# A change to a kernel

A Trainium2 kernel in Tile. Each change is traced through the code before it is run; then its result is given, and at the end why.

## The inputs

From the reference program:

~~~python
D_MODEL = 1024
BATCH = 1
SEQ = 2048
DEPTH = 1
D_A = D_MODEL
D_B = D_MODEL
D_MIX = D_A + D_B
N_GROUPS_A = 8
N_HEADS_B = 8
HEAD_DIM_B = D_B // N_HEADS_B
CHUNK = 128
SHORT_CONV = 3
FILTER_EMB = 33
FILTER_HIDDEN = 64
DECAY_TARGET = 1e-2
FAST_DECAY_PCT = 0.3
SLOW_DECAY_PCT = 1.5
D_IN = 4 * D_A + 3 * D_B
EPS = 1e-6
kernel_name = "hyena_gmlp_parallel_hybrid_block"
_drawn_inputs = setup_inputs
def setup_inputs(seed: int = 0) -> dict:
    key = jax.random.key(seed)
    ks = jax.random.split(key, 24)
    n = jax.random.normal
    f32 = jnp.float32
    return {
        "x": n(ks[0], (BATCH, SEQ, D_MODEL), f32),
        "pre_norm_w": 1.0 + 0.05 * n(ks[1], (D_MODEL,), f32),
        "w_in": n(ks[2], (D_MODEL, D_IN), f32) * D_MODEL ** -0.5,
        "conv_w": n(ks[3], (SHORT_CONV, 3 * D_A), f32) * SHORT_CONV ** -0.5,
        "conv_b": 0.01 * n(ks[4], (3 * D_A,), f32),
        "filt_w1": n(ks[5], (FILTER_EMB, FILTER_HIDDEN), f32) * FILTER_EMB ** -0.5,
        "filt_b1": 0.1 * n(ks[6], (FILTER_HIDDEN,), f32),
        "filt_freq1": 1.0 + 0.05 * n(ks[7], (FILTER_HIDDEN,), f32),
        "filt_w2": n(ks[8], (FILTER_HIDDEN, FILTER_HIDDEN), f32) * FILTER_HIDDEN ** -0.5,
        "filt_b2": 0.1 * n(ks[9], (FILTER_HIDDEN,), f32),
        "filt_freq2": 1.0 + 0.05 * n(ks[10], (FILTER_HIDDEN,), f32),
        "filt_w3": n(ks[11], (FILTER_HIDDEN, FILTER_HIDDEN), f32) * FILTER_HIDDEN ** -0.5,
        "filt_b3": 0.1 * n(ks[12], (FILTER_HIDDEN,), f32),
        "filt_freq3": 1.0 + 0.05 * n(ks[13], (FILTER_HIDDEN,), f32),
        "filt_w_out": n(ks[14], (FILTER_HIDDEN, 2 * D_A), f32) * FILTER_HIDDEN ** -0.5,
        "hyena_skip": 0.1 * n(ks[15], (D_A,), f32),
        "sgu_norm_w": 1.0 + 0.05 * n(ks[16], (D_B,), f32),
        "sgu_norm_b": 0.01 * n(ks[17], (D_B,), f32),
        "sgu_w": n(ks[18], (N_HEADS_B, CHUNK, CHUNK), f32) * CHUNK ** -0.5,
        "sgu_b": 1.0 + 0.05 * n(ks[19], (N_HEADS_B, CHUNK), f32),
        "w_out": n(ks[20], (D_MIX, D_MODEL), f32) * D_MIX ** -0.5,
        "post_norm_w": 1.0 + 0.05 * n(ks[21], (D_MODEL,), f32),
    }
def setup_inputs(seed=0):
    import zlib
    import numpy as np
    out = dict(_drawn_inputs(seed))
    spreads = {}
    factors = {'conv_b': 59.329,
     'filt_w1': 2.876,
     'filt_b1': 8.0,
     'filt_freq1': 8.0,
     'filt_w2': 2.987,
     'filt_b2': 8.0,
     'filt_freq2': 8.0,
     'filt_w3': 2.784,
     'filt_b3': 8.0,
     'filt_freq3': 34.555,
     'sgu_norm_b': 8.0}
    for name, (base, spread) in spreads.items():
        noise = np.random.default_rng([zlib.crc32(name.encode()), seed]).standard_normal(out[name].shape)
        drawn = base * np.exp(spread * noise) if base else spread * noise
        out[name] = __import__('jax').numpy.asarray(drawn.astype(out[name].dtype))
    for name, factor in factors.items():
        out[name] = (out[name] * factor).astype(out[name].dtype)
    return out
~~~

## The kernel

This version passes the check below. Parts that the changes do not touch are left out, as marked.

~~~python
from contextlib import ExitStack
import numpy as np
import concourse.bass as bass
from concourse import mybir
F32 = mybir.dt.float32
F32R = mybir.dt.float32r
AF = mybir.ActivationFunctionType
ALU = mybir.AluOpType
PSUM = bass.MemoryType.PSUM
DRAM = bass.MemoryType.DRAM
D = 1024
L = 2048
NJ = 16
# ... lines 14 to 20 left out
def _split(a):
    a = np.asarray(a, np.float64)
    m, e = np.frexp(a)
    hi = np.ldexp(np.rint(m * 4096.0) / 4096.0, e)
    return hi.astype(np.float32), (a - hi).astype(np.float32)
def _dft_tables():
# ... lines 27 to 29 left out
    slots = np.concatenate([np.arange(0, 128, 2), np.arange(1, 128, 2)]).reshape(32, 4)
    f1 = np.zeros((128, 32, 2, 4))
    g1 = np.zeros((32, 2, 4, 128))
    t2 = np.zeros((32, 2, 4, 16, 2, 4, 16))
# ... lines 34 to 60 left out
    f1 = np.stack(_split(ff), 1)
    g1 = g1.reshape(2, 128, 128).transpose(1, 0, 2) / n
    tv = np.stack([t2.reshape(32, 128, 128), v2.reshape(32, 128, 128)], 2)
# ... lines 64 to 66 left out
def _filter_tables():
# ... lines 68 to 75 left out
    deltas = np.abs(_linspace(lt / 1.5, lt / 0.3, D))
    dec = np.exp((-t * deltas[None, :]).astype(np.float64)).astype(f32)
    df = dec.reshape(128, NJ, D).transpose(1, 0, 2)
# ... lines 79 to 81 left out
def _consts():
    f1, ff, g1, tv = _dft_tables()
    z, dec = _filter_tables()
    sgn = np.ones((128, 2), np.float32)
    sgn[:64] = -1
    sgn[[0, 64], 1] = 0
# ... lines 88 to 94 stand in the diff
class TakeU(Take):
    def c11(self, A, s1):
        self.r1 = self.b.wide([128, 18, 64], "r1")
        self.b.add(self.r1[:, 1:9].rearrange("q j p -> q (j p)"), A, s1)
    def c22(self, C, u3):
        self.rv = self.b.wide([128, 18, 64], "rv")
        self.b.add(self.rv[:, 9:17].rearrange("q j p -> q (j p)"), C, u3)
    def c21(self, B):
        self.nc.scalar.copy(self.rv[:, 1:9].rearrange("q j p -> q (j p)"), B)
    def c12(self, C, u2):
        self.b.add(self.r1[:, 9:17].rearrange("q j p -> q (j p)"), C, u2)
        self.b.go(self.b.u_job(self.h, self.c, self.r1, self.rv))
class TakeG(Take):
    def c11(self, A, s1):
        self.r0 = self.b.wide([128, 18, 64], "r0")
        self.b.add(self.r0[:, 1:9].rearrange("q j p -> q (j p)"), A, s1)
# ... lines 111 to 120 left out
class TakeB(Take):
    def c11(self, A, s1):
        self.sg = self.b.wide([128, 1024], "sg")
        s = self.sg[:, :512]
        self.b.add(s, A, s1)
        self.nc.scalar.activation(s, s, AF.Silu)
    def c22(self, C, u3):
        self.ug = self.b.wide([128, 1024], "ug")
# ... lines 129 to 146 left out
class TakeV(Take):
    def put(self, vr, n):
        return vr[:, :, 8 * n:8 * n + 8].rearrange("d b j p -> d j b p")
    def view(self, v):
        return v.rearrange("d (j b p) -> d j b p", j=8, b=8)
    def c11(self, A, s1):
        self.v0 = self.b.wide([128, 8, NJ, 8], "v0")
        self.b.add(self.put(self.v0, 0), A, s1, self.view)
# ... lines 155 to 161 left out
        for n, vr in enumerate((self.v0, self.v1)):
            self.b.go(self.b.v_job(self.h, self.c + n, vr))
class Body:
    def __init__(self, tc, i, out):
        self.tc, self.nc, self.i, self.out = tc, tc.nc, i, out
        self.active, self.src, self.rate, self.acc, self.fp = [], iter(()), 0.0, 0.0, None
# ... lines 168 to 182 left out
        for n, _ in enumerate(fg):
# ... lines 184 to 188 left out
    def background(self, jobs, rate):
        self.src, self.rate = jobs, rate
# ... lines 191 to 195 left out
    def split(self, eng, raw, pool, tag, bufs, copy=None):
        hi = pool.tile(list(raw.shape), F32R, name="hi", tag=tag, bufs=bufs)
        (copy or self.nc.scalar.copy)(hi, raw)
        lo = pool.tile(list(raw.shape), F32R, name="lo", tag=tag, bufs=bufs)
        eng.tensor_tensor(lo, raw, hi.bitcast(F32), op=ALU.subtract)
        return hi, lo
    def mm3(self, ps, sh, sl, mh, ml, first=True, last=True, **kw):
        t = self.nc.tensor
        t.matmul(ps, sh, mh, start=first, stop=False, **kw)
        t.matmul(ps, sl, mh, start=False, stop=False, **kw)
        t.matmul(ps, sh, ml, start=False, stop=last, **kw)
    def bank(self, tag):
        return self.pp.tile([128, 512], F32, tag=tag, name=tag, bufs={"proj": 4, "a": 2, "b": 2}[tag])
    def f(self, name, dt=F32):
        return self.fp.tile([128, 512], dt, name=name, tag="f", bufs=self.nf)
    def ld(self, name):
        return self.fp.tile([128, 512], F32, name=name, tag="ld", bufs=self.nl)
    def wide(self, shape, name):
        return self.fp.tile(shape, F32, name=name, tag="wide", bufs=self.nw_)
    def fsplit(self, eng, raw):
        return self.split(eng, raw, self.fp, "f", self.nf)
    def build(self):
        with ExitStack() as st:
            self.pp = st.enter_context(self.pool("pp", space=PSUM))
            self.dp = st.enter_context(self.pool("dp", space=DRAM))
            self.cp = st.enter_context(self.pool("cp"))
# ... lines 222 to 228 stand in the diff
            self.VM = dram("VM", [8, 128, 8, 128])
            self.U0 = dram("U0", [8, 128, D])
# ... lines 231 to 237 stand in the diff
            U = lambda h: [(h, "U", c, 8 + c, 16 + c) for c in range(8)]
            G = lambda h: [(h, "G", c, c, 24 + c) for c in range(8)]
            B = lambda h: [(h, "B", c, 48 + c, 32 + c) for c in range(8)]
# ... lines 241 to 252 stand in the diff
                    self.nw_ = 3
                    with self.pool("mlp") as ml:
                        self.mlp(ml)
                    with self.pool("k1") as kp:
                        self.background(self.k1_jobs(kp), 1.4)
# ... lines 258 to 280 stand in the diff
            with self.pool("op") as op:
                self.out_phase(op)
    def load_consts(self):
        nc, i, cp = self.nc, self.i, self.cp
        self.rc = cp.tile([128, 8], F32, name="rc")
        self.ident = cp.tile([128, 128], F32, name="ident")
        nc.scalar.dma_start(self.ident, i["c_id"])
        self.ones = cp.tile([128, 128], F32, name="ones")
        nc.vector.memset(self.ones, 1.0)
        self.eps = cp.tile([128, 1], F32, name="eps")
        nc.vector.memset(self.eps, EPS)
        self.edge = cp.tile([128, 24, 2], F32, name="edge")
        self.gedge = cp.tile([128, 8], F32, name="gedge")
        self.fix = cp.tile([128, 24], F32, name="fix")
        nc.scalar.activation(self.rc[:, 0:1], self.eps, AF.Sqrt)
    def load_more(self):
        nc, i, cp = self.nc, self.i, self.cp
        self.sgn = cp.tile([128, 2], F32, name="sgn")
        nc.sync.dma_start(self.sgn, i["c_sgn"])
        self.cw = cp.tile([128, 24, 3], F32, name="cw")
        nc.sync.dma_start(self.cw, i["conv_w"])
        self.cb = cp.tile([128, 24], F32, name="cb")
        nc.sync.dma_start(self.cb, i["conv_b"])
        self.nw = cp.tile([128, 8], F32, name="nw")
        nc.sync.dma_start(self.nw, i["sgu_norm_w"])
        self.nb = cp.tile([128, 8], F32, name="nb")
# ... lines 307 to 333 stand in the diff
        ps = self.bank(tag)
        for k in range(4):
# ... lines 336 to 383 stand in the diff
        nc.sync.dma_start(pw, self.i["pre_norm_w"].partition_broadcast(128))
        for i in range(4):
# ... lines 386 to 405 stand in the diff
        nc.scalar.activation(sd, ss, AF.Sqrt, bias=self.eps, scale=1.0 / D)
        rs = pool.tile([128, 1], F32, name="rs", bufs=2)
        nc.vector.reciprocal(rs, sd)
        return rs
    def prep_begin(self, n):
        nc = self.nc
        if n >= len(self.order):
            return None
        h, kind, c, b1, b2 = self.order[n]
        raw = lambda: self.rp.tile([128, 2, 512], F32, name="wraw", tag="wraw", bufs=3)
        again = (kind, c) in self.seen
        self.seen.add((kind, c))
        w = [self.i["w_in"][b].rearrange("p (h k) c -> p h (k c)", h=2) for b in (b1, b2)]
        r1, r2 = raw(), raw()
# ... lines 420 to 426 stand in the diff
            eng.tensor_tensor(t, x, y, op=op)
            return t
        s1 = comb(nc.vector, r2[:, 0], r2[:, 1], ALU.add)
# ... lines 430 to 436 stand in the diff
        nc = self.nc
        key, src, again, units = rec
        u = len(units)
        w = self.wp.tile([128, 2, 512], F32R, name="wu", tag="wu", bufs=5)
# ... lines 441 to 453 stand in the diff
        self.nc.scalar.copy(s, ps)
        return s
    def add(self, out, ps, sn, view=lambda v: v):
        self.nc.vector.tensor_tensor(out, view(ps), view(sn), op=ALU.add)
    def product(self, x, w, u, ps, first=True, last=True):
        po = ps.rearrange("q (i t) -> q i t", i=4)
        for k in range(4):
            c = slice(k * 128, k * 128 + 128)
            self.mm3(po, w[u][:, 0, c], w[u][:, 1, c], x[u][:, 0, :, c], x[u][:, 1, :, c],
                     first and k == 0, k == 3, skip_group_check=True)
    def finish_pair(self, new):
        if self.prev is None:
            return
        x, w, take, B, C, u2 = self.prev
        self.prev = None
        self.product(x, w, 5, B, first=False)
# ... lines 470 to 472 left out
        self.product(x, w, 6, C, first=False)
# ... lines 474 to 481 left out
    def stream(self, pairs, new=None):
        for n in range(pairs):
            h, kind, c, b1, b2 = self.order[self.at]
            take = {"U": TakeU, "G": TakeG, "B": TakeB, "V": TakeV}[kind](self, h, c)
            key, _, _, w = self.next_w
            x, rec = dict(self.X), self.next_w
# ... lines 488 to 490 left out
            B = self.bank("proj")
            self.product(x, w, 0, B)
            s1 = self.snap(B, "s1")
            self.reload(change, 0)
            while len(w) < 7:
                self.prep_unit(rec)
            self.at += 1
# ... lines 498 to 511 stand in the diff
            C = self.bank("proj")
            self.product(x, w, 3, C)
            self.reload(change, 3)
            self.prep_unit(self.next_w)
            yield
            self.product(x, w, 4, B, first=False)
            u3 = self.snap(B, "s1")
            take.c22(C, u3)
            self.reload(change, 4)
            self.prep_unit(self.next_w)
            yield
            self.prev = (x, w, take, B, C, u2)
            if n == pairs - 1:
                yield from self.finish_pair(change)
    def mlp(self, mp):
# ... lines 527 to 555 left out
                k = mp.tile([128, 512], F32, name="kk", bufs=2)
# ... lines 557 to 565 left out
        for c in range(2):
# ... lines 567 to 569 left out
            for d, src in enumerate((t.rearrange("q (j p) -> q j p", j=4), rev)):
                hi = mp.tile([128, 4, 128], F32R, name="ghi", bufs=2)
                nc.scalar.copy(hi, src)
                lo = mp.tile([128, 4, 128], F32, name="glo", bufs=2)
                nc.vector.tensor_tensor(lo, src, hi.bitcast(F32), op=ALU.subtract)
                for r, part in enumerate((hi.bitcast(F32), lo)):
                    for h in range(2):
                        sl = part[64 * h:64 * h + 64]
                        j0 = 8 * h + 4 * c
                        rows = slice(64 * r, 64 * r + 64)
# ... lines 580 to 584 left out
                        if j0 == 0:
                            nc.sync.dma_start(self.GD[0, rows, 1, 1:128], sl[:, 3, 0:127])
                            nc.sync.dma_start(self.GD[0, rows, 1, 0:1], sl[:, 3, 0:1])
    def k1_jobs(self, kp):
        nc, i = self.nc, self.i
        for hf in range(2):
            cs = slice(hf * 512, hf * 512 + 512)
            st = {}
            yield self.k1_weights(kp, cs, st)
            for _ in range(2):
                yield iter(())
            for j in list(range(1, NJ)) + [0]:
                yield self.k1_job(kp, cs, st, j)
    def k1_weights(self, kp, cs, st):
        nc, i = self.nc, self.i
# ... lines 600 to 606 stand in the diff
            nc.gpsimd.memset(lo[64:128].bitcast(F32), 0.0)
            st["w"].append((hi, lo))
        st["l1"] = kp.tile([128, 2, 512], F32, name="l1")
        nc.gpsimd.memset(st["l1"], 0.0)
        yield
    def k1_job(self, kp, cs, st, j):
        nc = self.nc
        gd = kp.tile([128, 2, 128], F32R, name="gd", bufs=2)
        nc.gpsimd.dma_start(gd, self.GD[j])
        dd = kp.tile([128, 2, 512], F32, name="dd", bufs=2)
        nc.sync.dma_start(dd, self.i["c_dec"][j][:, :, cs])
        yield
        l1 = st["l1"]
        for d in range(2):
            wh, wl = st["w"][d]
            ps = self.bank("a")
# ... lines 623 to 635 stand in the diff
            for d in range(2):
                nc.tensor.matmul(ps, self.ones, l1[:, d], start=d == 0, stop=d == 1)
            le, ri = l1[0:1, 0], l1[0:1, 1]
            nc.vector.tensor_scalar(le, ps[0:1], EPS, None, op0=ALU.add)
            nc.vector.tensor_tensor(sk, sk, le, op=ALU.mult)
            nc.vector.reciprocal(ri, le)
            nc.sync.dma_start(self.RB[cs].rearrange("(o c) -> o c", o=1), ri)
            for d in range(2):
                nc.vector.tensor_tensor(s[d][0:1], s[d][0:1], sk, op=ALU.add)
        yield
# ... lines 646 to 654 stand in the diff
        nc.scalar.copy(raw[:, 0, 1:64], raw[:, 16, 0:63])
        nc.scalar.copy(raw[:, 17, 0:63], raw[:, 1, 1:64])
        nc.gpsimd.memset(raw[:, 17, 63:64], 0.0)
        if h == 0:
            nc.gpsimd.memset(raw[:, 0, 0:1], 0.0)
        else:
            nc.scalar.copy(raw[:, 0, 0:1], self.edge[:, blk, 0:1])
        v = t.rearrange("q (j p) -> q j p", p=64)
        nc.scalar.activation(v, raw[:, 1:17], AF.Identity, bias=self.cb[:, blk:blk + 1], scale=wv(1))
        nc.vector.scalar_tensor_tensor(v, raw[:, 0:16], wv(0), v, op0=ALU.mult, op1=ALU.add)
        nc.vector.scalar_tensor_tensor(v, raw[:, 2:18], wv(2), v, op0=ALU.mult, op1=ALU.add)
        if h == 0:
            nc.scalar.copy(self.edge[:, blk, 0:1], raw[:, 16, 63:64])
            nc.scalar.copy(self.edge[:, blk, 1:2], t[:, 1023:1024])
# ... lines 669 to 674 left out
    def u_job(self, h, c, r1, rv):
        nc = self.nc
        t1 = self.wide([128, 1024], "t1")
# ... lines 678 to 683 left out
        t2 = self.wide([128, 1024], "t2")
# ... lines 685 to 689 left out
        for n in range(2):
            sl = slice(n * 512, n * 512 + 512)
            v1, v2 = [t[:, sl].rearrange("q (j p) -> q j p", j=8) for t in (t1, t2)]
            nc.vector.tensor_tensor(us[n][:, :, 1], v1, v2, op=ALU.mult)
        nc.vector.tensor_tensor(us[1][:, 7, 0, 63:64], self.fix[:, 8 + c:9 + c], self.fix[:, 16 + c:17 + c], op=ALU.mult)
        yield
        self.go(self.staggered([self.u1_job(c, n, us[n // 2]) for n in range(4)]))
    def u1_job(self, c, n, ut):
        nc = self.nc
        ps = self.bank("a")
        for q in range(4):
            tok = ut[:, 4 * (n % 2) + q].rearrange("q h p -> q (h p)")
            nc.tensor.transpose(ps[:, q * 128:(q + 1) * 128], tok, self.ident)
        uh = self.f("uh", F32R)
        nc.scalar.copy(uh, ps)
# ... lines 705 to 716 stand in the diff
        self.conv(t, r0, c, h)
        rc = self.rc[:, c:c + 1]
        if h == 0:
            nc.vector.tensor_scalar(self.gedge[:, c:c + 1], sg[:, 1023:1024], rc, None, op0=ALU.mult)
        yield
        nc.vector.scalar_tensor_tensor(sg, sg, rc, t, op0=ALU.mult, op1=ALU.mult)
        nc.sync.dma_start(self.XG[:, :, c, 64 * h:64 * h + 64].rearrange("j q p -> q j p"), sg.rearrange("q (j p) -> q j p", j=NJ))
        if h:
            e = self.edge[:, c, 0:1]
            nc.vector.tensor_tensor(e, self.fix[:, c:c + 1], self.gedge[:, c:c + 1], op=ALU.mult)
# ... lines 727 to 735 stand in the diff
        nc.vector.scalar_tensor_tensor(bi, ps[:, :128], self.nb[:, hd:hd + 1], bi, op0=ALU.mult, op1=ALU.add)
        for n in range(2):
            self.go(self.mix_job(hd, n, vr, sw, bi))
            yield
        yield
# ... lines 741 to 750 stand in the diff
        for q in range(4):
            nc.tensor.transpose(ps[:, q * 128:q * 128 + 128], vr[:, 4 * n + q].rearrange("d j p -> d (j p)"), self.ident)
        bs = fp.tile([128, 4, 6], F32, name="bs", bufs=2)
        mv = fp.tile([128, 4, 2], F32, name="mv", bufs=2)
# ... lines 755 to 757 left out
        rs = fp.tile([128, 4], F32, name="rs", bufs=2)
        nc.scalar.activation(rs, mv[:, :, 1], AF.Sqrt, bias=self.eps)
        nc.vector.reciprocal(rs, rs)
        vn = self.f("vn")
        for q in range(4):
            sl = slice(q * 128, q * 128 + 128)
            nc.vector.tensor_scalar(vn[:, sl], ps[:, sl], mv[:, q, 0:1], rs[:, q:q + 1], op0=ALU.subtract, op1=ALU.mult)
        yield
        ps = self.bank("b")
        for q in range(4):
            sl = slice(q * 128, q * 128 + 128)
            nc.tensor.matmul(ps[:, sl], vn[:, sl], sw, start=True, stop=True)
        mx = vr[:, 4 * n:4 * n + 4].rearrange("d q j p -> d q (j p)")
        bv = bi.unsqueeze(1).broadcast_to((128, 4, 128))
        nc.vector.scalar_tensor_tensor(mx, ps.rearrange("d (q s) -> d q s", q=4), self.nw[:, hd:hd + 1], bv, op0=ALU.mult, op1=ALU.add)
    def gated(self, h, hd, n, vr, ug):
        uv = ug.rearrange("d (j b p) -> d j b p", j=8, b=8)
        self.nc.vector.tensor_tensor(uv, uv, vr[:, :, 8 * n:8 * n + 8].rearrange("d b j p -> d j b p"), op=ALU.mult)
# ... lines 776 to 840 stand in the diff
        for h in range(2):
            for j in range(NJ):
                yield self.inv_job(j, h)
    def inv_job(self, j, h):
# ... lines 845 to 861 stand in the diff
        ps = self.bank("a")
        for q in range(4):
            nc.tensor.transpose(ps[:, q * 128:q * 128 + 128], y[:, q * 128:q * 128 + 128], self.ident)
        nc.vector.tensor_tensor(xg, ps, xg, op=ALU.mult)
        nc.sync.dma_start(self.Y[j, :, 4 * h:4 * h + 4], xg.rearrange("q (c p) -> q c p", c=4))
    def load_wo(self, u):
        if u == 0:
            self.xh, self.xl = [], []
        if u % 2 == 0:
            self.xh.append(self.xp.tile([128, 4, D], F32R, name=f"wo{u}", tag=f"x{u}"))
            if u < 6:
                return
            lo = [self.wp.tile([128, D], F32R, name="wol", tag="wu", bufs=5) for _ in range(4)]
        else:
            t = self.xp.tile([128, 4, D], F32R, name=f"wo{u}", tag=f"x{u}")
            lo = [t[:, q] for q in range(4)]
        self.xl.append(lo)
        nc, n = self.nc, u // 2
        for q in range(4):
            c = 4 * n + q
            raw = self.wide([128, D], "wo_raw")
            nc.sync.dma_start(raw, self.i["w_out"][c * 128:(c + 1) * 128])
            nc.scalar.copy(self.xh[n][:, q], raw)
            nc.vector.tensor_tensor(lo[q], raw, self.xh[n][:, q].bitcast(F32), op=ALU.subtract)
    def out_mms(self, ps, h, r, hi, lo):
        sl = slice(h * 512, h * 512 + 512)
        for q in range(4):
# ... lines 889 to 907 stand in the diff
        for j in range(2):
            parts = self.first_tokens(j)
            self.banks[j] = [self.bank("proj" if j == 0 else "b") for _ in range(2)]
            for h, r in [(h, r) for h in range(2) for r in range(3)] + [(0, 3), (1, 3)]:
                self.out_mms(self.banks[j][h], h, r, *parts[r])
    def out_phase(self, op):
        nc, i = self.nc, self.i
        xv = i["x"].rearrange("(p j) d -> j p d", j=NJ)
        ov = self.out.rearrange("(p j) d -> j p d", j=NJ)
        pw = op.tile([128, D], F32, name="pw")
        nc.scalar.dma_start(pw, i["post_norm_w"].partition_broadcast(128))
        jk = op.tile([128, 512], F32, name="jk")
        z = lambda: op.tile([128, 512], F32, name="z", bufs=4)
        xt = lambda j: op.tile([128, D], F32, name=f"xt{j % 2}")
        q = lambda j: op.tile([128, 8, 128], F32R, name=f"q{j % 2}", bufs=4)
        ld = lambda: op.tile([128, 8, 128], F32, name="yraw", bufs=4)
        first = {"z": [z()], 0: [xt(0)], 3: [q(3)], 1: [xt(1)], 2: [q(2)], "ld": [ld()]}
        take = lambda key, make: first[key].pop() if first.get(key) else make()
        parts = {}
        def load(j):
            parts[j] = []
            for r in range(2):
                raw = take("ld", ld)
                nc.sync.dma_start(raw, self.Y[j, :, 8 * r:8 * r + 8])
                hi, lo = take(j, lambda: q(j)), q(j)
# ... lines 933 to 935 left out
        for j in range(NJ):
# ... lines 937 to 942 left out
            else:
                banks = [self.bank("proj") for _ in range(2)]
                for h in range(2):
                    for r in range(4):
                        hi, lo = parts[j][r // 2]
# ... lines 948 to 951 left out
            ss = op.tile([128, 2], F32, name="ss", bufs=2)
# ... lines 953 to 959 left out
            rs = self.rstd(op, ss[:, 0:1])
# ... lines 961 to 990 left out
~~~

## The check

Each version is built for the chip and then run in the instruction-level simulator with its race detector on. The run must end, and the outputs must be finite and agree with the reference within bounds. A version can fail by a data race, a semaphore race, a deadlock, NaN or inf, wrong values, a read of memory that it has not written, or a refusal by the build. The simulator fills memory that was never written with NaN and refuses most reads of bytes that still belong to an earlier tile. Tile gives a tile its slot at its first write; tiles of one tag take their slots in the order in which the code first writes them, while other ready work may be reordered; a deadlock over slots is found when the kernel is built.

## Change 1, to the kernel above

~~~diff
--- before.py
+++ after.py
@@ -88,7 +88,7 @@
     return {"c_f1": f1, "c_ff": ff, "c_g1": g1, "c_tv": tv, "c_z": z, "c_dec": dec, "c_sgn": sgn,
             "c_id": np.eye(128, dtype=np.float32)}
 UNITS = range(7)
-SPILL = (1, 3, 4, 6)
+SPILL = (2, 3, 4, 6)
 class Take:
     def __init__(self, body, h, c):
         self.b, self.nc, self.h, self.c = body, body.nc, h, c
@@ -222,7 +222,7 @@
             dram = lambda n, s, dt=F32: self.dp.tile(s, dt, name=n)
             self.AU = dram("AU", [256, NJ, D])
             self.AK = dram("AK", [256, NJ, D])
-            self.KF = dram("KF", [2, 32, 128, 512])
+            self.KF = [dram(n, [2, 32, 64, 512]) for n in ("KR", "KI")]
             self.BY = dram("BY", [256, NJ, D])
             self.XG = dram("XG", [NJ, 128, 8, 128])
             self.UG = dram("UG", [8, 128, D])
@@ -231,7 +231,7 @@
             self.Y = dram("Y", [NJ, 128, 16, 128])
             self.RB = dram("RB", [D])
             self.GD = dram("GD", [NJ, 128, 2, 128])
-            self.XS = dram("XS", [7, 128, 2, 4, 512])
+            self.XS = dram("XS", [7, 128, 4, 512])
             self.load_consts()
             self.xp = st.enter_context(self.pool("xp"))
             self.yq = {}
@@ -241,12 +241,11 @@
             V = lambda h: [(h, "V", c, 40 + c, 41 + c) for c in range(0, 8, 2)]
             GV = lambda h: [p for n in range(4) for p in G(h)[2 * n:2 * n + 2] + V(h)[n:n + 1]]
             self.order = B(0) + U(0) + GV(0) + U(1) + GV(1) + B(1)
-            self.at, self.prev = 0, None
+            self.at, self.prev, self.to_spill = 0, None, []
             self.WS = {p[1:3]: dram(f"WS{p[1]}{p[2]}", [len(SPILL), 128, 2, 512]) for p in self.order[:28]}
             self.seen = set()
             self.wp = st.enter_context(self.pool("wp"))
             with self.pool("rp") as self.rp:
-                self.next_w = self.prep_begin(0)
                 with self.pool("xs") as xs:
                     self.x_phase(xs)
                 with self.pool("sg") as self.fp:
@@ -258,23 +257,25 @@
                         self.run(self.stream(8))
                         self.rest()
                 with self.pool("fa") as self.fp:
-                    self.nw_, self.nf = 4, 5
+                    self.nw_, self.nf = 4, 8
                     self.background(self.x_jobs(1), 0.25)
                     self.run(self.stream(8))
                     self.rest()
                 self.nc.sync.dma_start(self.rc, self.RB.rearrange("(c q) -> q c", c=8))
                 with self.pool("fd") as self.fp:
-                    self.nw_, self.nf, self.nl = 5, 6, 5
-                    self.background(self.kfft_jobs(), 1.75)
+                    self.nw_, self.nf, self.nl = 5, 2, 3
+                    self.background(self.kfft_jobs(), 0.85)
                     self.run(self.stream(12, 1))
                     self.rest()
                 with self.pool("fb") as self.fp:
-                    self.nw_, self.nf = 5, 6
+                    self.nw_, self.nf = 4, 3
+                    self.f1 = self.fp.tile([128, 2, 2, 128], F32R, name="f1")
+                    self.nc.gpsimd.dma_start(self.f1, self.i["c_f1"])
                     self.run(self.stream(8))
                     self.drain()
                 with self.pool("fc") as self.fp:
-                    self.nw_, self.nf, self.nl = 4, 5, 4
-                    self.background(self.fft_jobs(), 1.5)
+                    self.nw_, self.nf, self.nl = 4, 4, 2
+                    self.background(self.fft_jobs(), 1.0)
                     self.run(self.stream(20, "wo"))
                     self.rest()
                     self.first_out()
@@ -307,27 +308,21 @@
         nc.sync.dma_start(self.nb, i["sgu_norm_b"])
         self.ff = cp.tile([128, 2, 128], F32, name="ff", tag="dft")
         nc.sync.dma_start(self.ff, i["c_ff"])
-        self.f1 = cp.tile([128, 2, 2, 128], F32R, name="f1")
-        nc.gpsimd.dma_start(self.f1, i["c_f1"])
     def x_tile(self, u):
         return self.xp.tile([128, 2, 4, 512], F32R, name=f"x{u}", tag=f"x{u}")
-    def x_load(self, xs, h, i, bufs):
+    def x_load(self, pool, h, i, c, bufs, eng=None):
         xv = self.i["x"].rearrange("(p j) d -> j p d", j=NJ)
-        out = []
-        for c in range(2):
-            xt = xs.tile([128, D], F32, name="xt", bufs=bufs)
-            for r in range(2):
-                self.nc.sync.dma_start(xt[64 * r:64 * r + 64], xv[8 * c + 2 * i + r, 64 * h:64 * h + 64])
-            out.append(xt)
-        return out
-    def x_norm(self, xs, xts, pw):
-        nc = self.nc
-        for xn in xts:
-            ss = xs.tile([128, 1], F32, name="ss", bufs=2)
-            jk = self.junk(xs)
-            nc.scalar.activation(jk, xn, AF.Square, accum_out=ss)
-            rs = self.rstd(xs, ss)
-            nc.vector.scalar_tensor_tensor(xn, xn, rs, pw, op0=ALU.mult, op1=ALU.mult)
+        xt = pool.tile([128, D], F32, name="xt", bufs=bufs)
+        for r in range(2):
+            (eng or self.nc.sync).dma_start(xt[64 * r:64 * r + 64], xv[8 * c + 2 * i + r, 64 * h:64 * h + 64])
+        return xt
+    def x_norm(self, xs, xn, pw):
+        nc = self.nc
+        ss = xs.tile([128, 1], F32, name="ss", bufs=2)
+        jk = self.junk(xs)
+        nc.scalar.activation(jk, xn, AF.Square, accum_out=ss)
+        rs = self.rstd(xs, ss)
+        nc.vector.scalar_tensor_tensor(xn, xn, rs, pw, op0=ALU.mult, op1=ALU.mult)
     def junk(self, xs):
         return self.wide([128, D], "jk") if xs is self.fp else xs.tile([128, D], F32, name="jk")
     def x_turn(self, xn, half, tag):
@@ -336,48 +331,57 @@
             o = (4 * half + k) * 128
             self.nc.tensor.transpose(ps[:, k * 128:(k + 1) * 128], xn[:, o:o + 128], self.ident)
         return ps
-    def x_factors(self, raw, put, xts):
+    def x_sums(self, raw, put, b11, b21, xt):
         nc = self.nc
         tt = nc.vector.tensor_tensor
-        b12 = self.x_turn(xts[1], 0, "a")
+        b12 = self.x_turn(xt, 0, "a")
         r12 = raw("r12")
         nc.scalar.copy(r12, b12)
-        b11 = self.x_turn(xts[0], 0, "b")
-        put(0, b11, nc.vector)
         t1 = raw("t1")
-        tt(t1, r12, b11, op=ALU.subtract)
-        b22 = self.x_turn(xts[1], 1, "a")
+        tt(t1, b12, b11, op=ALU.subtract)
+        b22 = self.x_last = self.x_turn(xt, 1, "b")
         t2 = raw("t2")
         tt(t2, b22, t1, op=ALU.subtract)
-        put(1, t2, nc.gpsimd)
-        b21 = self.x_turn(xts[0], 1, "b")
-        put(2, b21, nc.vector)
-        put(3, t1, nc.gpsimd)
+        put(2, t2)
+        put(3, t1)
         t3 = raw("t3")
         tt(t3, b22, r12, op=ALU.subtract)
-        put(4, t3, nc.gpsimd)
+        put(6, b22)
+        put(4, t3)
         t4 = raw("t4")
         tt(t4, b21, t2, op=ALU.subtract)
-        put(5, t4, nc.gpsimd)
-        put(6, b22, nc.vector)
+        put(5, t4)
     def x_phase(self, xs):
         nc = self.nc
         pw = xs.tile([128, D], F32, name="pw")
         self.X = {u: self.x_tile(u) for u in UNITS}
-        xts = []
-        for i in range(4):
-            xts.append(self.x_load(xs, 0, i, 6))
-            if i == 0:
-                nc.sync.dma_start(pw, self.i["pre_norm_w"].partition_broadcast(128))
+        xts = {}
+        for c in range(2):
+            for i in range(4):
+                xts[c, i] = self.x_load(xs, 0, i, c, 4, nc.scalar if i % 2 else nc.sync)
+                if (c, i) == (0, 0):
+                    nc.gpsimd.dma_start(pw, self.i["pre_norm_w"].partition_broadcast(128))
+                if (c, i) == (0, 3):
+                    self.next_w = self.prep_begin(0)
         self.load_more()
+        def put(u, src, i, eng):
+            hi, lo = self.X[u][:, 0, i], self.X[u][:, 1, i]
+            nc.scalar.copy(hi, src)
+            eng.tensor_tensor(lo, src, hi.bitcast(F32), op=ALU.subtract)
+        keep = {}
         for i in range(4):
             with self.tc.high_priority(30):
-                self.x_norm(xs, xts[i], pw)
-            def put(u, src, eng, i=i):
-                hi, lo = self.X[u][:, 0, i], self.X[u][:, 1, i]
-                nc.scalar.copy(hi, src)
-                eng.tensor_tensor(lo, src, hi.bitcast(F32), op=ALU.subtract)
-            self.x_factors(lambda n: xs.tile([128, 512], F32, name=n, tag="t", bufs=6), put, xts[i])
+                self.x_norm(xs, xts[0, i], pw)
+            for half in range(2):
+                ps = self.x_turn(xts[0, i], half, "ab"[half])
+                put(half, ps, i, nc.vector)
+                keep[half, i] = xs.tile([128, 512], F32, name=f"b{half}", tag="b", bufs=8)
+                nc.scalar.copy(keep[half, i], ps)
+        for i in range(4):
+            with self.tc.high_priority(30):
+                self.x_norm(xs, xts[1, i], pw)
+            raw = lambda n: xs.tile([128, 512], F32, name=n, tag="t", bufs=4)
+            self.x_sums(raw, lambda u, src: put(u, src, i, nc.vector if u == 6 else nc.gpsimd), keep[0, i], keep[1, i], xts[1, i])
     def x_jobs(self, h):
         nc, fp = self.nc, self.fp
         pw = fp.tile([128, D], F32, name="pw")
@@ -386,20 +390,33 @@
             yield self.x_job(h, i, pw)
     def x_job(self, h, i, pw):
         nc, fp = self.nc, self.fp
-        xts = self.x_load(fp, h, i, 2)
-        yield
-        yield
-        self.x_norm(fp, xts, pw)
-        yield
-        def put(u, src, eng):
-            st = fp.tile([128, 2, 512], F32R, name="xst", bufs=2)
-            nc.scalar.copy(st[:, 0], src)
-            eng.tensor_tensor(st[:, 1], src, st[:, 0].bitcast(F32), op=ALU.subtract)
-            nc.sync.dma_start(self.XS[u, :, :, i], st.bitcast(F32))
-        self.x_factors(self.f, put, xts)
+        xts = [self.x_load(fp, h, i, c, 2) for c in range(2)]
+        yield
+        yield
+        for c in range(2):
+            self.x_norm(fp, xts[c], pw)
+        yield
+        b = []
+        for half in range(2):
+            b.append(self.f("b"))
+            nc.scalar.copy(b[half], self.x_turn(xts[0], half, "ab"[half]))
+            nc.sync.dma_start(self.XS[half, :, i], b[half])
+        yield
+        def put(u, src):
+            if u == 6:
+                src = self.f("b22")
+                nc.scalar.copy(src, self.x_last)
+            nc.sync.dma_start(self.XS[u, :, i], src)
+        self.x_sums(self.f, put, b[0], b[1], xts[1])
     def load_x(self, u):
-        self.X[u] = self.x_tile(u)
-        self.nc.sync.dma_start(self.X[u].bitcast(F32), self.XS[u])
+        nc = self.nc
+        self.X[u] = t = self.x_tile(u)
+        nc.sync.dma_start(t[:, 1].bitcast(F32), self.XS[u])
+        for n in range(2):
+            hi, lo = t[:, 0, 2 * n:2 * n + 2], t[:, 1, 2 * n:2 * n + 2]
+            with self.tc.high_priority(30):
+                nc.scalar.copy(hi, lo.bitcast(F32))
+                nc.vector.tensor_tensor(lo, lo.bitcast(F32), hi.bitcast(F32), op=ALU.subtract)
     def rstd(self, pool, ss):
         nc = self.nc
         sd = pool.tile([128, 1], F32, name="sd", bufs=2)
@@ -420,7 +437,7 @@
         nc.sync.dma_start(r1, w[0])
         if again:
             nc.sync.dma_start(r2[:, 1], w[1][:, 1])
-            return (kind, c), {0: r1[:, 0], 2: r1[:, 1], 5: r2[:, 1]}, again, []
+            return (kind, c), {0: r1[:, 0], 1: r1[:, 1], 5: r2[:, 1]}, again, []
         nc.sync.dma_start(r2, w[1])
         def comb(eng, x, y, op):
             t = self.rp.tile([128, 512], F32, name="ws", tag="ws", bufs=3)
@@ -430,7 +447,7 @@
         s2 = comb(nc.vector, s1, r1[:, 0], ALU.subtract)
         s3 = comb(nc.gpsimd, r1[:, 0], r2[:, 0], ALU.subtract)
         late = lambda: comb(nc.gpsimd, r1[:, 1], s2, ALU.subtract)
-        return (kind, c), {0: r1[:, 0], 1: s2, 2: r1[:, 1], 3: s1, 4: s3, 5: r2[:, 1], 6: late}, again, []
+        return (kind, c), {0: r1[:, 0], 1: r1[:, 1], 2: s2, 3: s1, 4: s3, 5: r2[:, 1], 6: late}, again, []
     def prep_unit(self, rec):
         if rec is None or len(rec[3]) == 7:
             return
@@ -441,13 +458,16 @@
         if again and u in SPILL:
             nc.sync.dma_start(w.bitcast(F32), self.WS[key][SPILL.index(u)])
         else:
-            if u == 3 and not again:
+            if u == 4 and not again:
                 src[6] = src[6]()
             nc.scalar.copy(w[:, 0], src[u])
-            eng = nc.gpsimd if u in ((0, 2, 5) if again else (2, 5)) else nc.vector
+            eng = nc.gpsimd if u in ((0, 1, 5) if again else (1, 5)) else nc.vector
             eng.tensor_tensor(w[:, 1], src[u], w[:, 0].bitcast(F32), op=ALU.subtract)
-            if u in SPILL and not again:
-                nc.sync.dma_start(self.WS[key][SPILL.index(u)], w.bitcast(F32))
+        for spill in self.to_spill:
+            nc.sync.dma_start(*spill)
+        self.to_spill = []
+        if u in SPILL and not again:
+            self.to_spill = [(self.WS[key][SPILL.index(u)], w.bitcast(F32))]
         units.append(w)
     def snap(self, ps, tag):
         s = self.rp.tile([128, 512], F32, name="sn", tag=tag)
@@ -498,14 +518,14 @@
             self.next_w = self.prep_begin(self.at)
             yield
             yield from self.finish_pair(None)
-            self.product(x, w, 1, B, first=False)
-            u2 = self.snap(B, "s2")
+            A = self.bank("proj")
+            self.product(x, w, 1, A)
+            take.c11(A, s1)
             self.reload(change, 1)
             self.prep_unit(self.next_w)
             yield
-            A = self.bank("proj")
-            self.product(x, w, 2, A)
-            take.c11(A, s1)
+            self.product(x, w, 2, B, first=False)
+            u2 = self.snap(B, "s2")
             self.reload(change, 2)
             self.prep_unit(self.next_w)
             yield
@@ -600,7 +620,7 @@
         wo = i["filt_w_out"].rearrange("q (d c) -> q d c", d=2)[:, :, cs]
         st["w"] = []
         for d in range(2):
-            wr = kp.tile([128, 512], F32, name="wr", tag="kq", bufs=6)
+            wr = kp.tile([128, 512], F32, name="wr", tag="kq", bufs=4)
             for r in range(2):
                 nc.sync.dma_start(wr[64 * r:64 * r + 64], wo[:, d])
             hi, lo = self.split(nc.vector, wr, kp, "kw", 4)
@@ -623,13 +643,13 @@
             nc.tensor.matmul(ps, gd[:, d], wh, start=True, stop=False)
             nc.tensor.matmul(ps, gd[:, d], wl, start=False, stop=True)
             nc.vector.tensor_tensor(dd[:, d], ps, dd[:, d], op=ALU.mult)
-        s = [kp.tile([128, 512], F32, name="s", tag="kq", bufs=6) for _ in range(2)]
+        s = [kp.tile([128, 512], F32, name="s", tag="kq", bufs=4) for _ in range(2)]
         nc.vector.tensor_tensor(s[0], dd[:, 0], dd[:, 1], op=ALU.add)
         nc.vector.tensor_tensor(s[1], dd[:, 0], dd[:, 1], op=ALU.subtract)
         nc.scalar.activation(dd, dd, AF.Abs)
         nc.vector.tensor_tensor(l1, l1, dd, op=ALU.add)
         if j == 0:
-            sk = kp.tile([1, 512], F32, name="sk", tag="kq", bufs=6)
+            sk = kp.tile([1, 512], F32, name="sk", tag="kq", bufs=4)
             nc.sync.dma_start(sk, self.i["hyena_skip"][cs].rearrange("(o c) -> o c", o=1))
             yield
             ps = self.bank("a")
@@ -646,9 +666,9 @@
         for d in range(2):
             ps = self.bank("b")
             nc.tensor.matmul(ps, self.ff[:, d], s[d], start=True, stop=True)
-            ev = kp.tile([128, 512], F32, name="ev", tag="kq", bufs=6)
+            ev = kp.tile([128, 512], F32, name="ev", bufs=3)
             nc.scalar.copy(ev, ps)
-            nc.sync.dma_start(self.AK[128 * d:128 * d + 128, j, cs], ev)
+            nc.scalar.dma_start(self.AK[128 * d:128 * d + 128, j, cs], ev)
     def conv(self, t, raw, blk, h):
         nc = self.nc
         wv = lambda k: self.cw[:, blk, k:k + 1]
@@ -705,12 +725,13 @@
         ul = self.f("ul", F32R)
         nc.vector.tensor_tensor(ul, ps, uh.bitcast(F32), op=ALU.subtract)
         yield
+        ev = self.fp.tile([128, 2, 512], F32, name="ev", bufs=2)
         for d in range(2):
             ps = self.bank("b")
             self.mm3(ps, self.f1[:, 0, d], self.f1[:, 1, d], uh, ul)
-            ev = self.f("ev")
-            nc.scalar.copy(ev, ps)
-            nc.sync.dma_start(self.AU[128 * d:128 * d + 128, 4 * n:4 * n + 4, c * 128:c * 128 + 128], ev.rearrange("r (j c) -> r j c", j=4))
+            nc.scalar.copy(ev[:, d], ps)
+        for d in range(2):
+            nc.scalar.dma_start(self.AU[128 * d:128 * d + 128, 4 * n:4 * n + 4, c * 128:c * 128 + 128], ev[:, d].rearrange("r (j c) -> r j c", j=4))
     def g_job(self, h, c, r0, sg):
         nc = self.nc
         t = self.wide([128, 1024], "t")
@@ -727,9 +748,9 @@
             nc.sync.dma_start(self.XG[NJ - 1, :, c, 63:64], e)
     def v_job(self, h, hd, vr):
         nc, i, fp = self.nc, self.i, self.fp
-        sw = fp.tile([128, 128], F32, name="sw", bufs=2)
+        sw = fp.tile([128, 128], F32, name="sw", bufs=1)
         nc.sync.dma_start(sw, i["sgu_w"][hd])
-        bi = fp.tile([128, 128], F32, name="bi", bufs=2)
+        bi = fp.tile([128, 128], F32, name="bi", bufs=1)
         nc.sync.dma_start(bi, i["sgu_b"][hd].partition_broadcast(128))
         ps = self.bank("a")
         nc.tensor.matmul(ps[:, :128], self.ones, sw, start=True, stop=True)
@@ -741,10 +762,10 @@
         if h:
             nc.sync.dma_start(self.VM[hd], vr.rearrange("d b j p -> d b (j p)"))
             return
+        ug = self.two("ug")
+        nc.sync.dma_start(ug, self.UG[hd].rearrange("q (n c) -> q n c", n=2))
         for n in range(2):
-            ug = self.ld("ug")
-            nc.sync.dma_start(ug, self.UG[hd, :, n * 512:(n + 1) * 512])
-            self.gated(h, hd, n, vr, ug)
+            self.gated(h, hd, n, vr, ug[:, n])
     def mix_job(self, hd, n, vr, sw, bi):
         nc, fp = self.nc, self.fp
         ps = self.bank("a")
@@ -776,65 +797,78 @@
         self.nc.sync.dma_start(self.Y[8 * n:8 * n + 8, :, 8 + hd, 64 * h:64 * h + 64].rearrange("j d p -> d j p"), ug.rearrange("d (j p) -> d j p", j=8))
     def kfft_jobs(self):
         for hf in range(2):
-            for g in range(32):
+            for g in range(0, 32, 2):
                 yield self.kfft_job(g, hf)
+    def two(self, name, dt=F32):
+        return self.fp.tile([128, 2, 512], dt, name=name, tag="two", bufs=self.nl)
     def fft_raw(self, g, hf, src):
-        raw = self.ld("raw")
-        self.nc.sync.dma_start(raw, src[8 * g:8 * g + 8, :, hf * 512:hf * 512 + 512].rearrange("r j c -> (r j) c"))
+        raw = self.two("raw")
+        self.nc.sync.dma_start(raw, src[8 * g:8 * g + 16, :, hf * 512:hf * 512 + 512].rearrange("(g r) j c -> (r j) g c", g=2))
         return raw
     def kfft_job(self, g, hf):
         nc = self.nc
-        tv = self.fp.tile([128, 128], F32, name="tk", bufs=2)
-        nc.sync.dma_start(tv, self.i["c_tv"][g][:, 0])
+        tv = self.fp.tile([128, 2, 128], F32, name="tk", bufs=2)
+        nc.sync.dma_start(tv, self.i["c_tv"][g:g + 2, :, 0].rearrange("g q s -> q g s"))
         raw = self.fft_raw(g, hf, self.AK)
         yield
-        ps = self.bank("b")
-        nc.tensor.matmul(ps, tv, raw, start=True, stop=True)
-        ev = self.f("ev")
-        nc.scalar.copy(ev, ps)
-        nc.sync.dma_start(self.KF[hf, g], ev)
+        yield
+        ev = self.fp.tile([128, 2, 512], F32, name="ev", bufs=2)
+        for n in range(2):
+            ps = self.bank("b")
+            nc.tensor.matmul(ps, tv[:, n], raw[:, n], start=True, stop=True)
+            nc.scalar.copy(ev[:, n], ps)
+        for r in range(2):
+            nc.scalar.dma_start(self.KF[r][hf, g:g + 2].rearrange("g q c -> q g c"), ev[64 * r:64 * r + 64])
     def fft_jobs(self):
         self.back = [0, 0]
-        for g in range(32):
+        for g in range(0, 32, 2):
             yield self.fft_job(g, 0)
         v = self.inv_jobs()
-        for g in range(32):
+        for g in range(0, 32, 2):
             yield self.fft_job(g, 1)
-            if g > 6 and g % 2:
+            if g > 6:
                 yield next(v)
-        for _ in range(3):
+        for _ in range(4):
             yield next(v)
-        for _ in range(4):
-            yield iter(())
+        yield iter(())
         yield from v
     def fft_job(self, g, hf):
         nc = self.nc
-        tv = self.fp.tile([128, 2, 128], F32, name="tv", bufs=2)
-        nc.sync.dma_start(tv, self.i["c_tv"][g])
+        tv = []
+        for n in range(2):
+            tv.append(self.fp.tile([128, 2, 128], F32, name="tv", bufs=3))
+            nc.sync.dma_start(tv[n], self.i["c_tv"][g + n])
         raw = self.fft_raw(g, hf, self.AU)
         lo, up = slice(0, 64), slice(64, 128)
-        k = self.fp.tile([128, 2, 512], F32, name="k", bufs=2)
-        nc.sync.dma_start(k[lo, 0], self.KF[hf, g, lo])
-        nc.sync.dma_start(k[up, 0], self.KF[hf, g, lo])
-        nc.sync.dma_start(k[up, 1], self.KF[hf, g, up])
-        yield
-        u = self.bank("b")
-        nc.tensor.matmul(u, tv[:, 0], raw, start=True, stop=True)
-        a, b = self.f("pa"), self.f("pb")
-        nc.vector.tensor_tensor(a, u, k[:, 0], op=ALU.mult)
-        if g == 0:
-            nc.vector.tensor_tensor(a[64:65], u[64:65], k[64:65, 1], op=ALU.mult)
-        nc.vector.tensor_tensor(b[lo], u[up], k[up, 1], op=ALU.mult)
-        nc.vector.tensor_tensor(b[up], u[lo], k[up, 1], op=ALU.mult)
-        sc = self.sgn[:, 1:2] if g == 0 else self.sgn[:, 0:1]
-        nc.vector.scalar_tensor_tensor(a, b, sc, a, op0=ALU.mult, op1=ALU.add)
-        yield
-        ps = self.bank("b")
-        nc.tensor.matmul(ps, tv[:, 1], a, start=True, stop=True)
-        ev = self.f("ev")
-        nc.scalar.copy(ev, ps)
-        nc.sync.dma_start(self.BY[8 * g:8 * g + 8, :, hf * 512:hf * 512 + 512].rearrange("r j c -> (r j) c"), ev)
-        self.back[hf] += 1
+        kr = self.fp.tile([128, 2, 512], F32, name="kr", tag="kr", bufs=2)
+        ki = self.fp.tile([128, 512], F32, name="ki", bufs=2)
+        for rows in (lo, up):
+            nc.sync.dma_start(kr[rows], self.KF[0][hf, g:g + 2].rearrange("g q c -> q g c"))
+        nc.sync.dma_start(ki, self.KF[1][hf, g:g + 2].rearrange("g q c -> (g q) c"))
+        yield
+        prod = []
+        for n in range(2):
+            u = self.bank("b")
+            nc.tensor.matmul(u, tv[n][:, 0], raw[:, n], start=True, stop=True)
+            a, b = [self.rp.tile([128, 512], F32, name=m, tag="ws", bufs=3) for m in ("pa", "pb")]
+            k = ki[(lo, up)[n]]
+            nc.vector.tensor_tensor(a, u, kr[:, n], op=ALU.mult)
+            nc.vector.tensor_tensor(b[lo], u[up], k, op=ALU.mult)
+            nc.vector.tensor_tensor(b[up], u[lo], k, op=ALU.mult)
+            if g + n == 0:
+                nc.vector.tensor_tensor(a[64:65], u[64:65], k[0:1], op=ALU.mult)
+            sc = self.sgn[:, 1:2] if g + n == 0 else self.sgn[:, 0:1]
+            nc.vector.scalar_tensor_tensor(a, b, sc, a, op0=ALU.mult, op1=ALU.add)
+            prod.append(a)
+        yield
+        for n in range(2):
+            ps = self.bank("b")
+            nc.tensor.matmul(ps, tv[n][:, 1], prod[n], start=True, stop=True)
+            ev = self.f("ev")
+            nc.scalar.copy(ev, ps)
+            r = 8 * (g + n)
+            nc.scalar.dma_start(self.BY[r:r + 8, :, hf * 512:hf * 512 + 512].rearrange("r j c -> (r j) c"), ev)
+        self.back[hf] += 2
     def inv_jobs(self):
         self.g1 = self.cp.tile([128, 2, 128], F32, name="g1", tag="dft")
         self.nc.sync.dma_start(self.g1, self.i["c_g1"])
@@ -845,17 +879,14 @@
         nc, g1 = self.nc, self.g1
         assert self.back[h] == 32
         cs = slice(h * 512, h * 512 + 512)
-        raws = []
-        for d in range(2):
-            raw = self.ld("raw")
-            nc.sync.dma_start(raw, self.BY[128 * d:128 * d + 128, j, cs])
-            raws.append(raw)
-        yield
-        xg = self.ld("xg")
+        raw = self.two("raw")
+        nc.sync.dma_start(raw, self.BY[:, j, cs].rearrange("(d r) c -> r d c", d=2))
+        xg = self.f("xg")
         nc.sync.dma_start(xg.rearrange("q (c p) -> q c p", c=4), self.XG[j, :, 4 * h:4 * h + 4])
+        yield
         ps = self.bank("b")
         for d in range(2):
-            nc.tensor.matmul(ps, g1[:, d], raws[d], start=d == 0, stop=d == 1)
+            nc.tensor.matmul(ps, g1[:, d], raw[:, d], start=d == 0, stop=d == 1)
         y = self.f("y")
         nc.scalar.copy(y, ps)
         yield
@@ -889,19 +920,19 @@
             self.mm3(ps, hi[:, q], lo[:, q], self.xh[r][:, q, sl], self.xl[r][q][:, sl], r == 0 and q == 0, r == 3 and q == 3)
     def first_tokens(self, j):
         parts = []
-        for r in range(4):
-            raw = self.ld("yraw")
-            self.nc.sync.dma_start(raw.rearrange("q (c p) -> q c p", c=4), self.Y[j, :, 4 * r:4 * r + 4])
-            if j == 0 and r > 1:
-                hi, lo = self.fsplit(self.nc.vector, raw)
+        for s in range(2):
+            raw = self.two("yraw")
+            self.nc.sync.dma_start(raw.rearrange("q s (c p) -> q (s c) p", c=4), self.Y[j, :, 8 * s:8 * s + 8])
+            if j == 0 and s:
+                pair = [[self.f("yq", F32R) for _ in range(2)] for _ in range(2)]
             else:
-                if r % 2 == 0:
-                    tag, bufs = ("wide", self.nw_) if j else ("k", 2)
-                    pair = [self.fp.tile([128, 1024], F32R, name="yq", tag=tag, bufs=bufs) for _ in range(2)]
-                hi, lo = [x[:, r % 2 * 512:r % 2 * 512 + 512] for x in pair]
-                self.nc.scalar.copy(hi, raw)
-                self.nc.vector.tensor_tensor(lo, raw, hi.bitcast(F32), op=ALU.subtract)
-            parts.append([x.rearrange("q (c p) -> q c p", c=4) for x in (hi, lo)])
+                tag, bufs = ("wide", self.nw_) if j else ("kr", 2)
+                pair = [[t[:, 0], t[:, 1]] for t in [self.fp.tile([128, 2, 512], F32R, name="yq", tag=tag, bufs=bufs) for _ in range(2)]]
+            for r in range(2):
+                hi, lo = pair[0][r], pair[1][r]
+                self.nc.scalar.copy(hi, raw[:, r])
+                self.nc.vector.tensor_tensor(lo, raw[:, r], hi.bitcast(F32), op=ALU.subtract)
+                parts.append([x.rearrange("q (c p) -> q c p", c=4) for x in (hi, lo)])
         return parts
     def first_out(self):
         self.banks = {}
~~~

### Trace

1. The diff, in order.
   - `SPILL` becomes (2, 3, 4, 6). `KF` splits into `KR`/`KI`. `XS` loses its hi/lo axis.
   - `to_spill` is added, and `prep_begin(0)` moves into `x_phase`.
   - Pool counts: fa nf 8; fd nf 2, nl 3; fb nw_ 4, nf 3, with `f1` in its pool; fc nf 4, nl 2. Rates change.
   - `x_load`, `x_norm`, `x_sums`, `x_phase`, `x_job` and `load_x` are rewritten (tags xt, b, t, f; banks a and b).
   - Units 1 and 2 swap in `prep_begin`, `prep_unit` and `stream`.
   - Tag kq drops to 4, and `ev` gets its own tag.
   - `u1_job` uses a private `ev`. `v_job` gives `sw` and `bi` bufs=1 (was 2), and `ug` moves to tag two.
   - The fft jobs take two groups at a time; `pa`/`pb` move to tag ws. `inv_job` and `first_tokens` take new tags.

2. Does the unit swap stay consistent? Activations: `put(half, ps...)` writes b11 to unit 0 and b21 to unit 1, and `put(2, t2)` follows. Weights: `1: r1[:, 1], 2: s2`. In `stream`, `product(x, w, 1, A)` is the old unit 2, and `product(x, w, 2, B, first=False)` is the old unit 1. `s1` is snapped before B grows. All three places agree.

3. Can a deferred spill be lost? `to_spill` is flushed by the next `prep_unit` that passes the early return. Pair 27, the last fresh one, leaves unit 6 pending; pair 28's unit 0 flushes it. Key V6 is next read in GV(1), well after. The write is traced before the read, so Tile orders them.

4. Tag ws in `prep_begin`: s1, s2 and s3 fill 3 slots. `late` now runs at u == 4, after unit 3 has consumed s1, so s1's slot frees without needing `late`. In fc every pair is `again`, so no `comb` competes with `pa`/`pb` there.

5. `x_phase`: eight xt loads into 4 slots. `xts[1, 0]` waits for `xts[0, 0]`, freed by its transposes. These need `pw` (gpsimd queue), `ident` and banks a/b, none of which needs a c=1 load. The 8 `keep` tiles have 8 slots. Tag t holds 4: r12, t1, t2, t3; t4 takes r12's or t1's slot after t3. Each VectorE operation has at most one PSUM input (`tt(t1, b12, b11)` has b11 in SBUF), as the Trainium skill's PSUM page demands. GpSimd gets only t1 to t4.

6. `load_x`: the DMA fills `t[:, 1]` with 4×512, matching `XS[u]`. Each half copies to hi, then subtracts in place at identical addresses. All 7 units of XS are written: halves 0 and 1, then 2, 3, 6, 4, 5. Every byte has a writer before its read.

7. Is `f1` present for its readers? It is loaded in fb (U(1)), while fa runs U(0). Whether `u_job` returns before `u1_job` for h=0 lies in left-out lines; `us[n][:, :, 1]` with a `U0` buffer fits that. Nothing printed contradicts it.

8. fft pairing: `"(g r) j c -> (r j) g c"` gives 8·16 = 128 partitions and two groups. `ki` holds group g in rows 0 to 63 and g+1 in 64 to 127, picked by `(lo, up)[n]`. The g=0 fix reads `k[0:1]`, KI row 0, formerly `k[64:65, 1]`; it follows the general product and precedes the sign step, where `sgn[64, 1]` is 0. Inverse counts: g = 8 to 30 yields 12, plus 4 makes 16 for h=0; five further ticks precede the h=1 assertion. Values hold.

9. `first_tokens`: tag kr takes 2 tiles, f takes 4 of 4, and wide takes 4 of 4 for j=1. Tag two takes its raws in turn, each freed by its split. This closes.

10. Wide tiles in fb fall to 4 while c11 comes one unit earlier. Whether `us` comes from tag wide is left out, so this stays undecided.

11. `v_job` with one slot. Trip for c=0: TakeV runs `for n, vr in enumerate((self.v0, self.v1)): self.b.go(self.b.v_job(...))`, so heads 0 and 1 start together, without the `staggered` wrapper that `u_job` uses. Each head's first stage writes `sw` and `bi`, writes a bank "a" with `nc.tensor.matmul(ps[:, :128], self.ones, sw, ...)`, starts `mix_job` n=0 and yields. Only its second stage starts `mix_job` n=1.

12. Is head 1's `sw` able to obtain the single slot? Head 0's `sw` is read by `nc.tensor.matmul(ps[:, sl], vn[:, sl], sw, ...)` in mix(0,0) and mix(0,1). The slot frees only after mix(0,1).

13. What does mix(0,1) need? Its first act is `ps = self.bank("a")`, written by transposes. In code order head 1's first stage precedes head 0's second stage, provided active jobs advance one stage each (the scheduler lines are left out). Head 1's bank "a" write therefore comes earlier in that tag's first-write order.

14. The cycle: head 1's "a" write needs head 1's `sw`. That `sw` needs head 0's slot, which needs mix(0,1)'s matmuls. Those need its `vn`, and so its transposes into "a". Those must follow head 1's "a" write. A second free bank does not help, because first writes of a tag keep code order. `bi` repeats it. With 2 slots both heads held their own `sw`, so no such link existed. Reordering other ready work breaks none of these links.

15. Weighing: values, shapes and DRAM writers close. The sharpest finding is the slot cycle between `sw` (bufs=1) and bank tag "a" in the two `v_job`s of one pair, met when GV(0) is built. Its one unprinted premise is that `go` lets both heads run their first stage before either runs its second. The forecast is a deadlock found at the build.

Verdict before the run: it deadlocks (chance of passing: 36 in 100).

### Result

The version deadlocked.

~~~text
DeadlockException: Deadlock detected!
Tile x0_6621 (needed by I-6622, InstDMACopy from kernel.py::414) is waiting for a slot of tag 'x0' (without tag= or offset=, a tile's tag is its name) of pool 'xp' (bufs=1); all of that tag's slots are held by x0_128.
Tile x1_6711 (needed by I-6712, InstDMACopy from kernel.py::414) is waiting for a slot of tag 'x1' (without tag= or offset=, a tile's tag is its name) of pool 'xp' (bufs=1); all of that tag's slots are held by x1_129.
Tile x2_6735 (needed by I-6736, InstDMACopy from kernel.py::414) is waiting for a slot of tag 'x2' (without tag= or offset=, a tile's tag is its name) of pool 'xp' (bufs=1); all of that tag's slots are held by x2_130.
Tile x3_6766 (needed by I-6767, InstDMACopy from kernel.py::414) is waiting for a slot of tag 'x3' (without tag= or offset=, a tile's tag is its name) of pool 'xp' (bufs=1); all of that tag's slots are held by x3_131.
Tile x4_6790 (needed by I-6791, InstDMACopy from kernel.py::414) is waiting for a slot of tag 'x4' (without tag= or offset=, a tile's tag is its name) of pool 'xp' (bufs=1); all of that tag's slots are held by x4_132.
Tile x5_6811 (needed by I-6812, InstDMACopy from kernel.py::414) is waiting for a slot of tag 'x5' (without tag= or offset=, a tile's tag is its name) of pool 'xp' (bufs=1); all of that tag's slots are held by x5_133.
Tile x6_6890 (needed by I-6891, InstDMACopy from kernel.py::414) is waiting for a slot of tag 'x6' (without tag= or offset=, a tile's tag is its name) of pool 'xp' (bufs=1); all of that tag's slots are held by x6_134.
Tile sw_4816 (needed by I-4817, InstDMACopy from kernel.py::752) is waiting for a slot of tag 'sw' (without tag= or offset=, a tile's tag is its name) of pool 'fd' (bufs=1); all of that tag's slots are held by sw_4786.
[cut]
~~~

## Trying a fix

Steps 11 to 14 found this: `sw_4816` waits in pool `fd` (bufs=1) for `sw_4786`. Seven `x0` to `x6` reloads also wait, likely downstream; the message is cut. Chaining the heads lets one `sw` and one `bi` slot serve both, keeping the change's saving.

~~~diff
--- before.py
+++ after.py
@@ -160,6 +160,6 @@
     def c12(self, C, u2):
         self.b.add(self.put(self.v0, 1), C, u2, self.view)
-        for n, vr in enumerate((self.v0, self.v1)):
-            self.b.go(self.b.v_job(self.h, self.c + n, vr))
+        heads = enumerate((self.v0, self.v1))
+        self.b.go(step for n, vr in heads for step in self.b.v_job(self.h, self.c + n, vr))
 class Body:
     def __init__(self, tc, i, out):
~~~

Head 1's `sw` and `bi` are now written in code only after head 0's last stage, which already relies on both of its mixes being issued. The bank "a" order then no longer runs against the single slots, and no space is added. The new risk is that `v1` holds its `wide` slot for some stages longer. A second fault in the smaller pools of `fb` or `fc` may also have been hidden, so passing is likely but not sure. Chance of passing: 68 in 100.

The patched version passed the check.

The pass bears out the slot cycle and clears the later pools. The patch cures the fault for the check, and the patched version was not run on a chip. One slot each for `sw` and `bi` remains, and the interleaving of the two heads' stages is given up. That head 0's mixes are issued before its last stage is inferred from its use of `vr`, because the scheduler lines are left out.

## Why change 1 failed

A tag with one slot cannot serve two live tiles when the release of the first depends on work ordered behind the second. This follows from the stated slot rule: tiles of one tag are first written in code order, and a new tile needs a free slot. Before the change, the same loop started both heads together and `bufs=2` protected it, because each head held its own `sw`.

On a chip. The build stops while the instructions are being ordered, so no program exists and nothing reaches a chip.

The trace in hindsight. Steps 11 to 14 decided it. Step 13 rested on left-out scheduler lines, as it said; the message and the pass agree with that premise without printing it.

One statement is false. Step 14, "`bi` repeats it": the second head's first write to "a" is the matmul of `self.ones` and `sw`. `bi` is read by the `scalar_tensor_tensor` after it and, through `bv`, by the `mix_job`s, so that "a" write does not wait for `bi`; only the release of its bank does. One slot for `bi` alone, with two for `sw`, was not run.

Step 10 left open whether `nw_` of 4 in fb suffices, and step 7 whether `f1` is loaded before its readers. The patched version passed with both as the change set them, so neither was a fault for the check.

To carry over. When a tile's `bufs` is cut to 1, check whether two jobs started together each hold that tile across a `yield`, and whether the first holder's last read needs a bank or slot of a tag to which the second job makes an earlier first write that itself waits for the second job's own copy of that tile.
